# A change to a kernel

A Trainium2 kernel in Tile. Each change is traced through the code before it is run; then its result is given, and at the end why.

## The inputs

From the reference program:

~~~python
D_MODEL = 1024
BATCH = 1
SEQ = 2048
DEPTH = 2
N_A_LAYERS = DEPTH // 2
N_B_LAYERS = DEPTH - N_A_LAYERS
GLA_HEADS = 4
GLA_KEY_DIM = D_MODEL // 2
GLA_VAL_DIM = D_MODEL
GLA_HEAD_K = GLA_KEY_DIM // GLA_HEADS
GLA_HEAD_V = GLA_VAL_DIM // GLA_HEADS
GLA_GATE_RANK = 16
GLA_GATE_NORMALIZER = 16.0
GLA_CHUNK = 64
GLA_SPLITS = [GLA_KEY_DIM, 2 * GLA_KEY_DIM, 2 * GLA_KEY_DIM + GLA_VAL_DIM, 2 * GLA_KEY_DIM + 2 * GLA_VAL_DIM]
GLA_IN_DIM = 2 * GLA_KEY_DIM + 2 * GLA_VAL_DIM + GLA_GATE_RANK
SB_HEADS = 16
SB_HEAD_DIM = D_MODEL // SB_HEADS
SB_WIDTH = SB_HEADS * SB_HEAD_DIM
SB_QBLOCK = 128
RMS_EPS = 1e-6
kernel_name = 'yoco_gla_stickbreaking_adaln'
_first_inputs = setup_inputs
_narrow_inputs = setup_inputs
~~~

The reference program's inputs, by name, type and shape:

~~~text
x: float32 [1, 2048, 1024]
c: float32 [1, 1024]
norm_gain: float32 [2, 1024]
w_ada: float32 [2, 1024, 3072]
b_ada: float32 [2, 3072]
gla_w_in: float32 [1, 1024, 3088]
gla_w_gk2: float32 [1, 16, 512]
gla_b_gk: float32 [1, 512]
gla_o_gain: float32 [1, 256]
gla_w_out: float32 [1, 1024, 1024]
kv_gain: float32 [1024]
kv_w_ada: float32 [1024, 2048]
kv_b_ada: float32 [2048]
w_kv: float32 [1024, 2048]
sb_w_in: float32 [1, 1024, 2048]
sb_w_out: float32 [1, 1024, 1024]
final_gain: float32 [1024]
~~~

## The kernel

This version passes the check below. Lines that stand in the diff are not repeated here, as marked.

~~~python
from contextlib import ExitStack
import numpy as np
import concourse.bass as bass
import concourse.tile as tile
from concourse import mybir
from concourse._compat import with_exitstack
F32 = mybir.dt.float32
F32R = mybir.dt.float32r
AF = mybir.ActivationFunctionType
ALU = mybir.AluOpType
PSUM = bass.MemoryType.PSUM
DRAM = bass.MemoryType.DRAM
P = 128
D = 1024
KT = D // P
SEQ = 2048
TG = 512
NG = SEQ // TG
GH = 4
GV = 256
SBP = 8
EPS = 1e-6
GN = 16.0
QS = 128.0 ** -0.5
SCALE_B = 64.0 ** -0.5
@with_exitstack
def yoco_kernel(ctx: ExitStack, tc: tile.TileContext, I: dict, O: dict):
    nc = tc.nc
# ... lines 29 to 41 stand in the diff
    def t4(name, shape, dt=F32):
        return m4.tile(shape, dt, tag="m4", name=name)
    def tact(name):
# ... lines 45 to 50 stand in the diff
                            fill=0.0, base=0, channel_multiplier=1)
    mean_d = cpool.tile([P, P], F32, tag="mean_d", name="mean_d")
    nc.vector.memset(mean_d, 1.0 / D)
    mean_v = cpool.tile([P, P], F32, tag="mean_v", name="mean_v")
    nc.vector.memset(mean_v, 1.0 / GV)
    ones = cpool.tile([P, 1], F32, tag="ones", name="ones")
    nc.vector.memset(ones, 1.0)
    epsc = cpool.tile([P, 1], F32, tag="epsc", name="epsc")
    nc.vector.memset(epsc, EPS)
    def vec(name, n):
        t = cpool.tile([P, n], F32, tag=name, name=f"v_{name}")
        nc.sync.dma_start(t, I[name])
        return t
    c_col = vec("c", KT)
    s_col = cpool.tile([P, KT], F32, tag="s_col", name="s_col")
    nc.scalar.activation(s_col, c_col, AF.Sigmoid)
    nc.vector.tensor_tensor(s_col, s_col, c_col, op=ALU.mult)
    b_ada = vec("b_ada", 48)
    norm_gain = vec("norm_gain", 16)
    kv_b_ada = vec("kv_b_ada", 16)
    kv_gain = vec("kv_gain", KT)
# ... lines 72 to 112 stand in the diff
        r = t2(f"r_{name}")
        q = t2(f"rq_{name}")
        nc.scalar.activation(r, ms, AF.Ln, bias=epsc)
        nc.scalar.activation(r, r, AF.Exp, scale=-0.5)
        nc.scalar.activation(q, r, AF.Square)
        nc.vector.scalar_tensor_tensor(q, ms, epsc, q, op0=ALU.add, op1=ALU.mult)
        nc.vector.tensor_scalar(q, q, -0.5, 1.5, op0=ALU.mult, op1=ALU.add)
        nc.vector.tensor_tensor(r, r, q, op=ALU.mult)
        return r
    def sumsq(name, xs):
        acc = t2(f"ss_{name}")
        for i, x in enumerate(xs):
            if i == 0:
                nc.scalar.activation(acc, x, AF.Square)
            else:
                s = t2(f"sq_{name}_{i}")
                nc.scalar.activation(s, x, AF.Square)
                nc.vector.tensor_tensor(acc, acc, s, op=ALU.add)
        return acc
    def split(dst, src):
        nc.scalar.activation(dst[:, 0], src, AF.Copy)
# ... lines 134 to 139 stand in the diff
                raw = wraw.tile([P, D], F32, tag="wraw", name=f"wa_{name}_{j}_{kt}")
                nc.sync.dma_start(raw, w[kt * P:(kt + 1) * P, (j0 + j) * D:(j0 + j + 1) * D])
                s = s_col[:, kt:kt + 1]
                if kt == 0:
# ... lines 144 to 155 stand in the diff
        return a, cond[:, 0:8]
# ... lines 157 to 163 stand in the diff
            t = t4(f"x_{g}_{i}", [P, 2, TG])
# ... lines 165 to 176 stand in the diff
            xn = t2(f"xn_{g}_{kt}")
            nc.vector.tensor_tensor(xn, xs[kt], r, op=ALU.mult)
            nc.scalar.activation(xn, xn, AF.Identity, bias=b[:, kt:kt + 1], scale=a[:, kt:kt + 1])
            split(h, xn)
            hs.append(h)
        return hs
    masks = t4("masks", [P, 2, TG])
    nc.gpsimd.memset(masks, 1.0)
    nc.gpsimd.memset(masks[:, 0].rearrange("p (c t) -> p c t", t=64)[:, :, 0:1], 0.0)
    nc.gpsimd.memset(masks[:, 1].rearrange("p (c t) -> p c t", t=128)[:, :, 0:1], 0.0)
    state = t4("state", [P, GH, GV])
    nc.gpsimd.memset(state, 0.0)
    lrw = cpool.tile([P, KT, 32], F32R, tag="lrw", name="lrw")
    gk2 = cpool.tile([32, 512], F32, tag="gk2", name="gk2")
    def gate_weights():
        raw = m2.tile([P, KT, 16], F32, tag="m2", name="lrw_raw")
        nc.sync.dma_start(raw, I["w_lr"])
        nc.scalar.activation(lrw[:, :, 0:16], raw, AF.Copy)
# ... lines 195 to 387 stand in the diff
        nc.vector.scalar_tensor_tensor(L.k[B, 0], pk[A], bk[A], L.k[A, 0].bitcast(F32),
# ... lines 389 to 405 stand in the diff
        L.v = t4(f"v2_{n}", [P, 4, 2, 2, 64], F32R)
# ... lines 407 to 499 stand in the diff
        for f in range(KT):
# ... lines 501 to 515 stand in the diff
def _blocks(w, n):
    w = np.asarray(w)
    return np.ascontiguousarray(w.reshape(KT, P, w.shape[1] // n, n).transpose(2, 1, 0, 3))
def _pair(a, b, n=P):
    return np.ascontiguousarray(np.concatenate([_blocks(a, n), _blocks(b, n)], axis=3))
def layout(inp):
    inp = {k: np.asarray(v) for k, v in inp.items()}
    wi = inp["gla_w_in"][0]
    kd = 512
    return {
        "x": np.ascontiguousarray(inp["x"][0].reshape(NG, TG, KT, P).transpose(0, 3, 2, 1)),
        "c": _col(inp["c"]),
        "b_ada": _col(inp["b_ada"]),
        "norm_gain": _col(inp["norm_gain"]),
        "kv_b_ada": _col(inp["kv_b_ada"]),
        "kv_gain": _col(inp["kv_gain"]),
        "final_gain": _col(inp["final_gain"]),
        "b_gk": _col(inp["gla_b_gk"]),
        "o_gain": _col(inp["gla_o_gain"]),
        "w_ada": inp["w_ada"],
        "kv_w_ada": inp["kv_w_ada"],
        "w_kq": _pair(wi[:, kd:2 * kd], wi[:, 0:kd]),
        "w_v": _blocks(wi[:, 2 * kd:2 * kd + D], 256),
        "w_g": _blocks(wi[:, 2 * kd + D:2 * kd + 2 * D], 256),
        "w_lr": _blocks(wi[:, 2 * kd + 2 * D:], 16)[0],
        "w_gk2": inp["gla_w_gk2"][0],
        "w_out0": _blocks(inp["gla_w_out"][0], 256),
        "w_kv": _pair(inp["w_kv"][:, :D], inp["w_kv"][:, D:]),
        "w_qg": _pair(inp["sb_w_in"][0][:, :D], inp["sb_w_in"][0][:, D:]),
        "w_out1": _blocks(inp["sb_w_out"][0], 256),
    }
def kernel(**inputs):
    import concourse.bacc as _bacc
    from concourse.bass_utils import run_bass_kernel_spmd as _run
    nc = _bacc.Bacc("TRN2", target_bir_lowering=False, num_devices=1)
    arrays, I = {}, {}
    for name, a in layout(inputs).items():
        arrays[f"in_{name}_dram"] = a = np.ascontiguousarray(a)
        I[name] = nc.dram_tensor(f"in_{name}_dram", a.shape, mybir.dt.from_np(a.dtype), kind="ExternalInput").ap()
    O = {"y": nc.dram_tensor("out_y_dram", (NG, P, KT, TG), F32, kind="ExternalOutput").ap()}
    with tile.TileContext(nc) as tc:
        yoco_kernel(tc, I, O)
    r = _run(nc, [arrays], core_ids=[0])
    y = r.results[0]["out_y_dram"]
    return np.ascontiguousarray(y.transpose(0, 3, 2, 1).reshape(1, SEQ, D))
~~~

## The check

Each version is built for the chip and then run in the instruction-level simulator with its race detector on. The run must end, and the outputs must be finite and agree with the reference within bounds. A version can fail by a data race, a semaphore race, a deadlock, NaN or inf, wrong values, a read of memory that it has not written, or a refusal by the build. The simulator fills memory that was never written with NaN and refuses most reads of bytes that still belong to an earlier tile. Tile gives a tile its slot at its first write; tiles of one tag take their slots in the order in which the code first writes them, while other ready work may be reordered; a deadlock over slots is found when the kernel is built.

## Change 1, to the kernel above

~~~diff
--- before.py
+++ after.py
@@ -29,13 +29,13 @@
     cpool = ctx.enter_context(tc.tile_pool(name="cpool", bufs=1))
     act = ctx.enter_context(tc.tile_pool(name="act", bufs=14))
     wraw = ctx.enter_context(tc.tile_pool(name="wraw", bufs=3))
-    wsp = ctx.enter_context(tc.tile_pool(name="wsp", bufs=10))
+    wsp = ctx.enter_context(tc.tile_pool(name="wsp", bufs=12))
     m4 = ctx.enter_context(tc.tile_pool(name="m4", bufs=12))
-    m2 = ctx.enter_context(tc.tile_pool(name="m2", bufs=20))
+    m2 = ctx.enter_context(tc.tile_pool(name="m2", bufs=18))
     pl = ctx.enter_context(tc.tile_pool(name="pl", bufs=2, space=PSUM))
-    pz = ctx.enter_context(tc.tile_pool(name="pz", bufs=3, space=PSUM))
+    pz = ctx.enter_context(tc.tile_pool(name="pz", bufs=2, space=PSUM))
     pw = ctx.enter_context(tc.tile_pool(name="pw", bufs=2, space=PSUM))
-    po = ctx.enter_context(tc.tile_pool(name="po", bufs=1, space=PSUM))
+    po = ctx.enter_context(tc.tile_pool(name="po", bufs=2, space=PSUM))
     dram = ctx.enter_context(tc.tile_pool(name="dram", bufs=1, space=DRAM))
     def t2(name, dt=F32):
         return m2.tile([P, TG], dt, tag="m2", name=name)
@@ -45,6 +45,7 @@
         return act.tile([P, 2, TG], F32R, tag="act", name=name)
     def bank(pool, name):
         return pool.tile([P, 512], F32, tag=pool.name, name=name)
+    ctx.enter_context(tc.manual_schedule(engines={mybir.EngineType.PE}))
     ident = cpool.tile([P, P], F32, tag="ident", name="ident")
     nc.gpsimd.memset(ident, 1.0)
     nc.gpsimd.affine_select(ident, ident, pattern=[[-1, P]], compare_op=ALU.is_equal,
@@ -72,41 +73,56 @@
     final_gain = vec("final_gain", KT)
     b_gk = vec("b_gk", GH)
     o_gain = vec("o_gain", 2)
-    def load_w(name, src, scale=None, bias_acc=None):
+    mods = {}
+    def load_half(name, src, hf):
+        raw = wraw.tile([P, 4, 256], F32, tag="wraw", name=f"wr_{name}_{hf}")
+        nc.sync.dma_start(raw, src[:, 4 * hf:4 * hf + 4, :])
+        hi = wsp.tile([P, 4, 256], F32R, tag="wsp", name=f"wh_{name}_{hf}")
+        lo = wsp.tile([P, 4, 256], F32R, tag="wsp", name=f"wl_{name}_{hf}")
+        return raw, hi, lo
+    def load_split(name, src):
         out = []
         for hf in range(2):
-            raw = wraw.tile([P, 4, 256], F32, tag="wraw", name=f"wr_{name}_{hf}")
-            nc.sync.dma_start(raw, src[:, 4 * hf:4 * hf + 4, :])
-            hi = wsp.tile([P, 4, 256], F32R, tag="wsp", name=f"wh_{name}_{hf}")
-            lo = wsp.tile([P, 4, 256], F32R, tag="wsp", name=f"wl_{name}_{hf}")
-            if scale is None:
-                nc.scalar.activation(hi, raw, AF.Copy)
-                nc.vector.tensor_tensor(lo, raw, hi.bitcast(F32), op=ALU.subtract)
-            else:
-                acc, shift = bias_acc
-                for j in range(4):
-                    kt = 4 * hf + j
-                    s = scale[:, kt:kt + 1]
-                    nc.scalar.activation(hi[:, j], raw[:, j], AF.Copy, scale=s)
-                    nc.vector.scalar_tensor_tensor(lo[:, j], raw[:, j], s, hi[:, j].bitcast(F32),
-                                                   op0=ALU.mult, op1=ALU.subtract)
-                    b = shift[:, kt:kt + 1]
-                    if kt == 0:
-                        nc.vector.tensor_scalar(acc, raw[:, j], b, None, op0=ALU.mult)
-                    else:
-                        nc.vector.scalar_tensor_tensor(acc, raw[:, j], b, acc,
-                                                       op0=ALU.mult, op1=ALU.add)
+            raw, hi, lo = load_half(name, src, hf)
+            nc.scalar.activation(hi, raw, AF.Copy)
+            nc.vector.tensor_tensor(lo, raw, hi.bitcast(F32), op=ALU.subtract)
+            out += [(hi[:, j], lo[:, j]) for j in range(4)]
+        return out
+    def load_scaled(name, src, out, mod, acc):
+        a, b = mod
+        for hf in range(2):
+            raw, hi, lo = load_half(name, src, hf)
+            out += [(hi[:, j], lo[:, j]) for j in range(4)]
             for j in range(4):
-                out.append((hi[:, j], lo[:, j]))
-        return out
-    def mm3(out, w, blk, x, n=KT):
-        for kt in range(n):
+                kt = 4 * hf + j
+                s = a[:, kt:kt + 1]
+                nc.scalar.activation(hi[:, j], raw[:, j], AF.Copy, scale=s)
+                nc.vector.scalar_tensor_tensor(lo[:, j], raw[:, j], s, hi[:, j].bitcast(F32),
+                                               op0=ALU.mult, op1=ALU.subtract)
+                s = b[:, kt:kt + 1]
+                if kt == 0:
+                    nc.vector.tensor_scalar(acc, raw[:, j], s, None, op0=ALU.mult)
+                else:
+                    nc.vector.scalar_tensor_tensor(acc, raw[:, j], s, acc, op0=ALU.mult, op1=ALU.add)
+                yield
+    def mm3(out, w, blk, x, order=range(KT), first=True, last=True):
+        end = len(order) - 1
+        for i, kt in enumerate(order):
             hi, lo = w[kt]
             hi = hi[:, blk * P:(blk + 1) * P]
             lo = lo[:, blk * P:(blk + 1) * P]
-            nc.tensor.matmul(out, hi, x[kt][:, 0], start=kt == 0, stop=False)
+            nc.tensor.matmul(out, hi, x[kt][:, 0], start=first and i == 0, stop=False)
             nc.tensor.matmul(out, hi, x[kt][:, 1], start=False, stop=False)
-            nc.tensor.matmul(out, lo, x[kt][:, 0], start=False, stop=kt == n - 1)
+            nc.tensor.matmul(out, lo, x[kt][:, 0], start=False, stop=last and i == end)
+            yield
+    def run(gen):
+        for _ in gen:
+            pass
+    def alongside(main, side, every=1):
+        for i, _ in enumerate(main):
+            if i % every == every - 1:
+                next(side, None)
+        run(side)
     def rstd(name, sq, mean):
         ms = bank(po, f"ms_{name}")
         nc.tensor.matmul(ms, mean, sq, start=True, stop=True)
@@ -134,6 +150,7 @@
         nc.vector.tensor_tensor(dst[:, 1], src, dst[:, 0].bitcast(F32), op=ALU.subtract)
     def ada(name, w, b, j0, n):
         cond = cpool.tile([P, 8 * n], F32, tag=f"cond_{name}", name=f"cond_{name}")
+        mods[name] = cond
         for j in range(n):
             acc = t4(f"aa_{name}_{j}", [P, D])
             for kt in range(KT):
@@ -144,12 +161,13 @@
                     nc.vector.tensor_scalar(acc, raw, s, None, op0=ALU.mult)
                 else:
                     nc.vector.scalar_tensor_tensor(acc, raw, s, acc, op0=ALU.mult, op1=ALU.add)
+                yield
             pc = bank(pl, f"pc_{name}_{j}")
             for f in range(8):
                 nc.tensor.matmul(pc[:, f:f + 1], acc[:, f * P:(f + 1) * P], ones, start=True, stop=True)
             nc.vector.tensor_tensor(cond[:, 8 * j:8 * j + 8], pc[:, 0:8],
                                     b[:, 8 * (j0 + j):8 * (j0 + j) + 8], op=ALU.add)
-        return cond
+            yield
     def modulation(name, gain, cond):
         a = cpool.tile([P, KT], F32, tag=f"a_{name}", name=f"a_{name}")
         nc.vector.scalar_tensor_tensor(a, cond[:, 8:16], 1.0, gain, op0=ALU.add, op1=ALU.mult)
@@ -157,7 +175,6 @@
     x1_d = [dram.tile([P, KT, TG], F32, tag=f"x1_{g}", name=f"x1_{g}") for g in range(NG)]
     xn_d = [dram.tile([P, KT, 2, TG], F32, tag=f"xn_{g}", name=f"xn_{g}") for g in range(NG)]
     og_d = [dram.tile([P, SBP, TG], F32, tag=f"og_{g}", name=f"og_{g}") for g in range(NG)]
-    mods = {}
     def load_x(g):
         xs = []
         for i in range(4):
@@ -165,12 +182,8 @@
             nc.sync.dma_start(t, I["x"][g][:, 2 * i:2 * i + 2, :])
             xs += [t[:, 0], t[:, 1]]
         return xs
-    def normed(g, xs):
-        r = rstd(f"x{g}", sumsq(f"x{g}", xs), mean_d)
-        if g == 0:
-            cond = ada("l0", I["w_ada"][0], b_ada, 0, 2)
-            mods["l0"] = modulation("l0", norm_gain[:, 0:8], cond)
-        a, b = mods["l0"]
+    def modulated(g, xs, r):
+        a, b = mods["l0m"]
         hs = []
         for kt in range(KT):
             h = tact(f"h_{g}_{kt}")
@@ -195,193 +208,273 @@
         nc.vector.tensor_tensor(lrw[:, :, 16:32], raw, lrw[:, :, 0:16].bitcast(F32), op=ALU.subtract)
         nc.sync.dma_start(gk2[0:16], I["w_gk2"])
         nc.sync.dma_start(gk2[16:32], I["w_gk2"])
-    def gla_gate(g, hs):
-        pr = bank(pl, f"plr_{g}")
+    def gate_low_rank(T):
+        pr = bank(po, f"plr_{T.g}")
         for kt in range(KT):
-            nc.tensor.matmul(pr[0:32], lrw[:, kt], hs[kt][:, 0], start=kt == 0, stop=False)
-            nc.tensor.matmul(pr[0:32], lrw[:, kt], hs[kt][:, 1], start=False, stop=kt == KT - 1)
-        lr = t2(f"lr_{g}")
-        nc.vector.tensor_copy(lr[0:32], pr[0:32])
-        return lr
-    def gla_head(g, h, hs, lr):
-        u = bank(pz, f"u_{g}_{h}")
-        nc.tensor.matmul(u, gk2[:, h * P:(h + 1) * P], lr[0:32], start=True, stop=True)
+            nc.tensor.matmul(pr[0:32], lrw[:, kt], T.hs[kt][:, 0], start=kt == 0, stop=False)
+            nc.tensor.matmul(pr[0:32], lrw[:, kt], T.hs[kt][:, 1], start=False, stop=kt == KT - 1)
+        T.lr = t2(f"lr_{T.g}")
+        nc.vector.tensor_copy(T.lr[0:32], pr[0:32])
+    def gate(T, h):
+        n = f"{T.g}_{h}"
+        u = bank(po, f"u_{n}")
+        nc.tensor.matmul(u, gk2[:, h * P:(h + 1) * P], T.lr[0:32], start=True, stop=True)
         bg = b_gk[:, h:h + 1]
-        gk = t2(f"gk_{g}_{h}")
-        e = t2(f"e_{g}_{h}")
+        gk = t2(f"gk_{n}")
+        e = t2(f"e_{n}")
         nc.vector.tensor_scalar(gk, u, bg, 0.0, op0=ALU.add, op1=ALU.min)
         nc.scalar.activation(e, u, AF.Abs, bias=bg)
         nc.scalar.activation(e, e, AF.Exp, scale=-1.0)
         nc.scalar.activation(e, e, AF.Ln, bias=1.0)
         nc.vector.tensor_tensor(gk, gk, e, op=ALU.subtract)
         b64 = e
-        b128 = t2(f"b128_{g}_{h}")
+        b128 = t2(f"b128_{n}")
         nc.vector.tensor_tensor_scan(b64, masks[:, 0], gk, 0.0, ALU.mult, ALU.add)
         nc.vector.tensor_tensor_scan(b128, masks[:, 1], gk, 0.0, ALU.mult, ALU.add)
         b64c = b64.rearrange("p (c t) -> p c t", t=64)
         b128c = b128.rearrange("p (c t) -> p c t", t=128)
-        wkq = load_w(f"kq{g}_{h}", I["w_kq"][h])
-        wv = load_w(f"v{g}_{h}", I["w_v"][h])
-        pk = bank(pl, f"pk_{g}_{h}")
-        mm3(pk, wkq, 0, hs)
-        bl = m2.tile([P, 8], F32, tag="bl", name=f"bl_{g}_{h}", bufs=2)
+        bl = m2.tile([P, 8], F32, tag="bl", name=f"bl_{n}", bufs=2)
         nc.vector.tensor_scalar(bl[:, 0:4], b128c[:, :, 127], 1.0 / GN, None, op0=ALU.mult)
         nc.vector.tensor_scalar(bl[:, 4:8], b64c[:, 0::2, 63], 1.0 / GN, None, op0=ALU.mult)
-        ke = gk
-        nc.scalar.activation(ke, b64, AF.Exp, scale=-1.0 / GN)
-        kf = t2(f"kf_{g}_{h}")
-        kn = t2(f"kn_{g}_{h}")
+        G = Piece()
+        G.ke, G.kf, G.kn, G.qe, G.qf = gk, t2(f"kf_{n}"), t2(f"kn_{n}"), b64, b128
+        nc.scalar.activation(G.ke, b64, AF.Exp, scale=-1.0 / GN)
         for s in range(4):
-            nc.scalar.activation(kf[:, s * P:(s + 1) * P], b128[:, s * P:(s + 1) * P], AF.Exp,
+            nc.scalar.activation(G.kf[:, s * P:(s + 1) * P], b128[:, s * P:(s + 1) * P], AF.Exp,
                                  bias=bl[:, s:s + 1], scale=-1.0 / GN)
-            nc.scalar.activation(kn[:, s * 64:(s + 1) * 64], b64c[:, 2 * s, :], AF.Exp,
+            nc.scalar.activation(G.kn[:, s * 64:(s + 1) * 64], b64c[:, 2 * s, :], AF.Exp,
                                  bias=bl[:, 4 + s:5 + s], scale=-1.0 / GN)
-        qe = b64
-        qf = b128
-        nc.scalar.activation(qe, b64, AF.Exp, scale=1.0 / GN)
-        nc.scalar.activation(qf, b128, AF.Exp, scale=1.0 / GN)
-        dec = m2.tile([P, 4], F32, tag="dec", name=f"dec_{g}_{h}", bufs=2)
-        nc.scalar.activation(dec, bl[:, 0:4], AF.Exp)
-        nc.vector.tensor_tensor(ke, pk, ke, op=ALU.mult)
-        nc.vector.tensor_tensor(kf, pk, kf, op=ALU.mult)
-        nc.vector.tensor_tensor(kn[:, 0:256].rearrange("p (c t) -> p c t", t=64),
-                                pk.rearrange("p (c t) -> p c t", t=64)[:, 0::2, :],
-                                kn[:, 0:256].rearrange("p (c t) -> p c t", t=64), op=ALU.mult)
-        pq = bank(pl, f"pq_{g}_{h}")
-        mm3(pq, wkq, 1, hs)
-        nc.vector.scalar_tensor_tensor(qe, pq, QS, qe, op0=ALU.mult, op1=ALU.mult)
-        nc.vector.scalar_tensor_tensor(qf, pq, QS, qf, op0=ALU.mult, op1=ALU.mult)
-        v = t4(f"v_{g}_{h}", [P, 4, GV])
+        nc.scalar.activation(G.qe, b64, AF.Exp, scale=1.0 / GN)
+        nc.scalar.activation(G.qf, b128, AF.Exp, scale=1.0 / GN)
+        G.dec = m2.tile([P, 4], F32, tag="dec", name=f"dec_{n}", bufs=3)
+        nc.scalar.activation(G.dec, bl[:, 0:4], AF.Exp)
+        T.G[h] = G
+    def qkv(T, h):
+        n = f"{T.g}_{h}"
+        G = T.G[h]
+        wv = load_split(f"v{n}", I["w_v"][h])
+        wkq = load_split(f"kq{n}", I["w_kq"][h])
+        G.v = t4(f"v_{n}", [P, 4, GV])
         for half in range(2):
-            pv = bank(pl, f"pv_{g}_{h}_{half}")
+            pv = bank(pl, f"pv_{n}_{half}")
             for s in range(2):
                 tb = 2 * half + s
                 o = pv[:, s * GV:(s + 1) * GV]
                 for kt in range(KT):
                     hi, lo = wv[kt]
-                    xh = hs[kt][:, 0, tb * P:(tb + 1) * P]
-                    xl = hs[kt][:, 1, tb * P:(tb + 1) * P]
+                    xh = T.hs[kt][:, 0, tb * P:(tb + 1) * P]
+                    xl = T.hs[kt][:, 1, tb * P:(tb + 1) * P]
                     nc.tensor.matmul(o, xh, hi, start=kt == 0, stop=False)
                     nc.tensor.matmul(o, xh, lo, start=False, stop=False)
                     nc.tensor.matmul(o, xl, hi, start=False, stop=kt == KT - 1)
-            nc.scalar.activation(v[:, 2 * half:2 * half + 2], pv, AF.Copy)
-        psc = bank(pw, f"psc_{g}_{h}")
+                    if kt % 2:
+                        yield
+            nc.scalar.activation(G.v[:, 2 * half:2 * half + 2], pv, AF.Copy)
+        pk = bank(pl, f"pk_{n}")
+        yield from mm3(pk, wkq, 0, T.hs)
+        nc.vector.tensor_tensor(G.ke, pk, G.ke, op=ALU.mult)
+        kn = G.kn[:, 0:256].rearrange("p (c t) -> p c t", t=64)
+        nc.vector.tensor_tensor(kn, pk.rearrange("p (c t) -> p c t", t=64)[:, 0::2, :], kn, op=ALU.mult)
+        nc.vector.tensor_tensor(G.kf, pk, G.kf, op=ALU.mult)
+        pq = bank(pl, f"pq_{n}")
+        yield from mm3(pq, wkq, 1, T.hs)
+        nc.vector.scalar_tensor_tensor(G.qe, pq, QS, G.qe, op0=ALU.mult, op1=ALU.mult)
+        nc.vector.scalar_tensor_tensor(G.qf, pq, QS, G.qf, op0=ALU.mult, op1=ALU.mult)
+    def gla(T, h):
+        n = f"{T.g}_{h}"
+        G = T.G.pop(h)
+        psc = bank(pw, f"psc_{n}")
         for s in range(4):
             c0 = s * P
-            nc.tensor.matmul(psc[:, c0:c0 + P], ke[:, c0:c0 + P], qe[:, c0:c0 + P], start=True, stop=True)
-            nc.tensor.matmul(psc[0:64, c0 + 64:c0 + P], kn[:, s * 64:(s + 1) * 64],
-                             qe[:, c0 + 64:c0 + P], start=True, stop=True)
-        sc = t2(f"sc_{g}_{h}")
+            nc.tensor.matmul(psc[:, c0:c0 + P], G.ke[:, c0:c0 + P], G.qe[:, c0:c0 + P], start=True, stop=True)
+            nc.tensor.matmul(psc[0:64, c0 + 64:c0 + P], G.kn[:, s * 64:(s + 1) * 64],
+                             G.qe[:, c0 + 64:c0 + P], start=True, stop=True)
+            yield
+        sc = t2(f"sc_{n}")
         nc.scalar.activation(sc, psc, AF.Copy)
         sc3 = sc.rearrange("p (c t) -> p c t", t=P)
         nc.gpsimd.affine_select(sc3, sc3, pattern=[[0, 4], [1, P]], compare_op=ALU.is_ge,
                                 fill=0.0, base=0, channel_multiplier=-1)
-        pkt = bank(pw, f"pkt_{g}_{h}")
+        pkt = bank(pw, f"pkt_{n}")
         for s in range(4):
-            nc.tensor.transpose(pkt[:, s * P:(s + 1) * P], kf[:, s * P:(s + 1) * P], ident)
-        kt_ = t2(f"kft_{g}_{h}")
-        nc.vector.tensor_copy(kt_, pkt)
-        pos = [bank(pz, f"po_{g}_{h}_{v2}") for v2 in range(2)]
+            nc.tensor.transpose(pkt[:, s * P:(s + 1) * P], G.kf[:, s * P:(s + 1) * P], ident)
+        kft = t2(f"kft_{n}")
+        nc.vector.tensor_copy(kft, pkt)
+        yield
+        yield
+        yield
+        pos = [bank(pz, f"po_{n}_{v2}") for v2 in range(2)]
         st = state[:, h]
         for s in range(4):
             for v2 in range(2):
                 o = pos[v2][:, s * P:(s + 1) * P]
-                nc.tensor.matmul(o, v[:, s, v2 * P:(v2 + 1) * P], sc[:, s * P:(s + 1) * P],
+                nc.tensor.matmul(o, G.v[:, s, v2 * P:(v2 + 1) * P], sc[:, s * P:(s + 1) * P],
                                  start=True, stop=False)
-                nc.tensor.matmul(o, st[:, v2 * P:(v2 + 1) * P], qf[:, s * P:(s + 1) * P],
+                nc.tensor.matmul(o, st[:, v2 * P:(v2 + 1) * P], G.qf[:, s * P:(s + 1) * P],
                                  start=False, stop=True)
-            pst = bank(pw, f"pst_{g}_{h}_{s}")
-            nc.tensor.matmul(pst[:, 0:GV], kt_[:, s * P:(s + 1) * P], v[:, s], start=True, stop=True)
-            nc.vector.scalar_tensor_tensor(st, st, dec[:, s:s + 1], pst[:, 0:GV],
+            pst = bank(pw, f"pst_{n}_{s}")
+            nc.tensor.matmul(pst[:, 0:GV], kft[:, s * P:(s + 1) * P], G.v[:, s], start=True, stop=True)
+            nc.vector.scalar_tensor_tensor(st, st, G.dec[:, s:s + 1], pst[:, 0:GV],
                                            op0=ALU.mult, op1=ALU.add)
-        r = rstd(f"o{g}_{h}", sumsq(f"o{g}_{h}", pos), mean_v)
-        on = t4(f"on_{g}_{h}", [P, 2, TG])
+            yield
+            yield
+        ss = sumsq(f"o{n}", pos)
+        yield
+        yield
+        yield
+        yield
+        r = rstd(f"o{n}", ss, mean_v)
+        on = t4(f"on_{n}", [P, 2, TG])
         for v2 in range(2):
             nc.vector.scalar_tensor_tensor(on[:, v2], pos[v2], o_gain[:, v2:v2 + 1], r,
                                            op0=ALU.mult, op1=ALU.mult)
-        return on
-    def gla_out_gate(g, h, hs, on):
-        wg = load_w(f"g{g}_{h}", I["w_g"][h])
-        ogs = []
+        T.on[h] = on
+        yield
+    def out_gate(T, h):
+        n = f"{T.g}_{h}"
+        wg = load_split(f"g{n}", I["w_g"][h])
         for v2 in range(2):
-            pg = bank(pl, f"pg_{g}_{h}_{v2}")
-            mm3(pg, wg, v2, hs)
-            sg = t2(f"sg_{g}_{h}_{v2}")
+            pg = bank(pl, f"pg_{n}_{v2}")
+            yield from mm3(pg, wg, v2, T.hs)
+            sg = t2(f"sg_{n}_{v2}")
             nc.scalar.activation(sg, pg, AF.Sigmoid)
             nc.vector.tensor_tensor(sg, pg, sg, op=ALU.mult)
+            T.sg[h, v2] = sg
+    def gated(T, h):
+        on = T.on.pop(h)
+        for v2 in range(2):
+            sg = T.sg.pop((h, v2))
             nc.vector.tensor_tensor(sg, on[:, v2], sg, op=ALU.mult)
-            og = tact(f"og_{g}_{h}_{v2}")
+            og = tact(f"og_{T.g}_{h}_{v2}")
             split(og, sg)
-            ogs.append(og)
-        return ogs
-    def gla_out(g, ogs):
-        if g == 0:
-            mods["g0"] = ada("g0", I["w_ada"][0], b_ada, 2, 1)
-        gate = mods["g0"]
-        x1s = []
+            T.og.append(og)
+    def out_proj(T):
+        g = T.g
+        gt = mods["g0"]
+        T.x1 = []
         for fp in range(4):
-            w = load_w(f"o{g}_{fp}", I["w_out0"][fp])
+            w = load_split(f"o{g}_{fp}", I["w_out0"][fp])
             x1 = t4(f"x1_{g}_{fp}", [P, 2, TG])
             nc.sync.dma_start(x1, I["x"][g][:, 2 * fp:2 * fp + 2, :])
             for j in range(2):
                 f = 2 * fp + j
                 py = bank(pl, f"py_{g}_{f}")
-                mm3(py, w, j, ogs)
-                nc.vector.scalar_tensor_tensor(x1[:, j], py, gate[:, f:f + 1], x1[:, j],
+                yield from mm3(py, w, j, T.og)
+                nc.vector.scalar_tensor_tensor(x1[:, j], py, gt[:, f:f + 1], x1[:, j],
                                                op0=ALU.mult, op1=ALU.add)
-                x1s.append(x1[:, j])
+                T.x1.append(x1[:, j])
             nc.sync.dma_start(x1_d[g][:, 2 * fp:2 * fp + 2, :], x1)
-        r = rstd(f"y{g}", sumsq(f"y{g}", x1s), mean_d)
+    def normed_out(T):
+        g = T.g
+        ss = sumsq(f"y{g}", T.x1)
+        for _ in range(16):
+            yield
+        r = rstd(f"y{g}", ss, mean_d)
         for f in range(KT):
-            nc.vector.tensor_tensor(x1s[f], x1s[f], r, op=ALU.mult)
+            nc.vector.tensor_tensor(T.x1[f], T.x1[f], r, op=ALU.mult)
             xn = tact(f"x1n_{g}_{f}")
-            split(xn, x1s[f])
+            split(xn, T.x1[f])
             nc.sync.dma_start(xn_d[g][:, f], xn.bitcast(F32))
-    def layer0():
-        hs = normed(0, load_x(0))
-        gate_weights()
-        for g in range(NG):
-            lr = gla_gate(g, hs)
-            ons = [gla_head(g, h, hs, lr) for h in range(GH)]
-            ogs = []
-            for h in range(GH):
-                ogs += gla_out_gate(g, h, hs, ons[h])
-            gla_out(g, ogs)
-            if g == 1:
-                cond = ada("kv", I["kv_w_ada"], kv_b_ada, 0, 2)
-                mods["kv"] = modulation("kv", kv_gain, cond)
-            if g == 2:
-                cond = ada("l1", I["w_ada"][1], b_ada[:, 24:48], 0, 3)
-                mods["l1"] = modulation("l1", norm_gain[:, 8:16], cond)
-                mods["g1"] = cond[:, 16:24]
-            if g + 1 < NG:
-                hs = normed(g + 1, load_x(g + 1))
+            yield
     class Piece:
         pass
-    def pair_weights(p):
+    def start_group(g):
+        T = Piece()
+        T.g, T.G, T.on, T.sg, T.og = g, {}, {}, {}, []
+        T.x = load_x(g)
+        T.ss = sumsq(f"x{g}", T.x)
+        return T
+    def chain(*gens):
+        for x in gens:
+            yield from x
+    def call(f, *a):
+        f(*a)
+        yield
+    def layer0():
+        T = start_group(0)
+        r = rstd("x0", T.ss, mean_d)
+        gate_weights()
+        run(ada("l0", I["w_ada"][0], b_ada, 0, 2))
+        mods["l0m"] = modulation("l0", norm_gain[:, 0:8], mods["l0"])
+        T.hs = modulated(0, T.x, r)
+        after = iter(())
+        slow = chain(ada("g0", I["w_ada"][0], b_ada, 2, 1))
+        for g in range(NG):
+            gate_low_rank(T)
+            gate(T, 0)
+            alongside(qkv(T, 0), chain(after, call(gate, T, 1)), 1)
+            for h in range(1, GH):
+                side = chain(gla(T, h - 1), call(gate, T, h + 1) if h + 1 < GH else ())
+                alongside(qkv(T, h), side, 1)
+                alongside(out_gate(T, h - 1), slow if g else chain(slow), 1 if g else 1)
+                gated(T, h - 1)
+            side = gla(T, GH - 1)
+            if g + 1 < NG:
+                N = start_group(g + 1)
+            alongside(out_gate(T, GH - 1), side, 1)
+            gated(T, GH - 1)
+            if g + 1 < NG:
+                r = rstd(f"x{g + 1}", N.ss, mean_d)
+                N.hs = modulated(g + 1, N.x, r)
+            run(out_proj(T))
+            after = normed_out(T)
+            if g == 0:
+                slow = ada("kv", I["kv_w_ada"], kv_b_ada, 0, 2)
+            if g == 1:
+                mods["kvm"] = modulation("kv", kv_gain, mods["kv"])
+                slow = ada("l1", I["w_ada"][1], b_ada[:, 24:48], 0, 3)
+            if g == 2:
+                mods["l1m"] = modulation("l1", norm_gain[:, 8:16], mods["l1"])
+                mods["g1"] = mods["l1"][:, 16:24]
+                slow = iter(())
+            if g + 1 < NG:
+                T = N
+        run(after)
+    A, B = slice(0, 64), slice(64, 128)
+    def new_weights(p):
         W = Piece()
-        accs = [m2.tile([P, 256], F32, tag="wacc", name=f"wacc_{p}_{i}", bufs=2) for i in range(2)]
-        W.kv = load_w(f"kv{p}", I["w_kv"][p], mods["kv"][0], (accs[0], mods["kv"][1]))
-        W.qg = load_w(f"qg{p}", I["w_qg"][p], mods["l1"][0], (accs[1], mods["l1"][1]))
+        W.acc = t2(f"wacc_{p}").rearrange("p (i f) -> p i f", i=2)
+        W.w, W.bias = {}, None
+        return W
+    def pair_weights(p, W, i):
+        which, m = (("w_kv", "kvm"), ("w_qg", "l1m"))[i]
+        W.w[which] = []
+        return load_scaled(f"{which}{p}", I[which][p], W.w[which], mods[m], W.acc[:, i])
+    def pair_bias(p, W):
         pb = bank(pl, f"pb_{p}")
         W.bias = m2.tile([P, 4], F32, tag="wbias", name=f"wbias_{p}", bufs=2)
         for i in range(4):
-            nc.tensor.matmul(pb[:, i:i + 1], accs[i // 2][:, (i % 2) * P:(i % 2 + 1) * P], ones,
+            nc.tensor.matmul(pb[:, i:i + 1], W.acc[:, i // 2, (i % 2) * P:(i % 2 + 1) * P], ones,
                              start=True, stop=True)
         nc.vector.tensor_copy(W.bias, pb[:, 0:4])
-        return W
-    def pair_linear(p, g, W, prev):
+    LIN_STEPS = 4 * KT + 1
+    def pair_linear(p, g, W, Ls):
         L = Piece()
+        prev = Ls[g - 1] if g else None
+        Ls.append(L)
         xs = []
         for kt in range(KT):
             x = tact(f"xb_{p}_{g}_{kt}")
             nc.sync.dma_start(x.bitcast(F32), xn_d[g][:, kt])
             xs.append(x)
         n = f"{p}_{g}"
+        pv = bank(pl, f"lv_{n}")
+        yield from mm3(pv, W.w["w_kv"], 1, xs)
+        if W.bias is None:
+            pair_bias(p, W)
         bk, bv, bq, bgt = [W.bias[:, i:i + 1] for i in range(4)]
-        A, B = slice(0, 64), slice(64, 128)
+        vt = t2(f"vt_{n}")
+        nc.scalar.activation(vt, pv, AF.Identity, bias=bv)
+        L.last = m2.tile([P, 1], F32, tag="vlast", name=f"vl_{n}", bufs=2)
+        nc.gpsimd.tensor_copy(L.last, vt[:, TG - 1:TG])
+        dv = t2(f"dv_{n}")
+        nc.vector.tensor_tensor(dv[:, 1:], vt[:, 1:], vt[:, 0:TG - 1], op=ALU.subtract)
+        if prev is None:
+            nc.gpsimd.tensor_copy(dv[:, 0:1], vt[:, 0:1])
+        else:
+            nc.gpsimd.tensor_tensor(dv[:, 0:1], vt[:, 0:1], prev.last, op=ALU.subtract)
         pk = bank(pl, f"lk_{n}")
-        mm3(pk, W.kv, 0, xs)
+        yield from mm3(pk, W.w["w_kv"], 0, xs)
         L.k = t4(f"k_{n}", [P, 2, TG], F32R)
         nc.scalar.activation(L.k[A, 0], pk[A], AF.Identity, bias=bk[A])
         nc.scalar.activation(L.k[B, 1], pk[B], AF.Identity, bias=bk[B])
@@ -389,17 +482,18 @@
                                        op0=ALU.add, op1=ALU.subtract)
         nc.vector.scalar_tensor_tensor(L.k[A, 1], pk[B], bk[B], L.k[B, 1].bitcast(F32),
                                        op0=ALU.add, op1=ALU.subtract)
-        pv = bank(pl, f"lv_{n}")
-        mm3(pv, W.kv, 1, xs)
-        vt = m2.tile([P, TG + 1], F32, tag="vt", name=f"vt_{n}", bufs=2)
-        nc.scalar.activation(vt[:, 1:], pv, AF.Identity, bias=bv)
-        if prev is None:
-            nc.gpsimd.memset(vt[:, 0:1], 0.0)
-        else:
-            nc.gpsimd.tensor_copy(vt[:, 0:1], prev.vt[:, TG:TG + 1])
-        L.vt = vt
-        dv = t2(f"dv_{n}")
-        nc.vector.tensor_tensor(dv, vt[:, 1:], vt[:, 0:TG], op=ALU.subtract)
+        pq = bank(pl, f"lq_{n}")
+        yield from mm3(pq, W.w["w_qg"], 0, xs)
+        L.q = t4(f"q_{n}", [P, 2, TG], F32R)
+        L.ql = t2(f"ql_{n}", F32R)
+        nc.scalar.activation(L.q[A, 0], pq[A], AF.Identity, bias=bq[A])
+        nc.scalar.activation(L.q[B, 1], pq[B], AF.Identity, bias=bq[B])
+        nc.gpsimd.dma_start(L.q[B, 0].bitcast(F32), L.q[A, 0].bitcast(F32))
+        nc.gpsimd.dma_start(L.q[A, 1].bitcast(F32), L.q[B, 1].bitcast(F32))
+        nc.vector.scalar_tensor_tensor(L.ql[A], pq[A], bq[A], L.q[A, 0].bitcast(F32),
+                                       op0=ALU.add, op1=ALU.subtract)
+        nc.vector.scalar_tensor_tensor(L.ql[B], pq[B], bq[B], L.q[B, 1].bitcast(F32),
+                                       op0=ALU.add, op1=ALU.subtract)
         pd = bank(pl, f"pd_{n}")
         for s in range(4):
             nc.tensor.transpose(pd[:, s * P:(s + 1) * P], dv[:, s * P:(s + 1) * P], ident)
@@ -407,93 +501,97 @@
         pd4 = pd.rearrange("p (s h d) -> p s h d", s=4, h=2)
         nc.scalar.activation(L.v[:, :, :, 0], pd4, AF.Copy)
         nc.vector.tensor_tensor(L.v[:, :, :, 1], pd4, L.v[:, :, :, 0].bitcast(F32), op=ALU.subtract)
-        pq = bank(pl, f"lq_{n}")
-        mm3(pq, W.qg, 0, xs)
-        L.q = t4(f"q_{n}", [P, 2, TG], F32R)
-        L.ql = t2(f"ql_{n}", F32R)
-        nc.scalar.activation(L.q[A, 0], pq[A], AF.Identity, bias=bq[A])
-        nc.scalar.activation(L.q[B, 1], pq[B], AF.Identity, bias=bq[B])
-        nc.scalar.activation(L.q[B, 0], pq[A], AF.Identity, bias=bq[A])
-        nc.scalar.activation(L.q[A, 1], pq[B], AF.Identity, bias=bq[B])
-        nc.vector.scalar_tensor_tensor(L.ql[A], pq[A], bq[A], L.q[A, 0].bitcast(F32),
-                                       op0=ALU.add, op1=ALU.subtract)
-        nc.vector.scalar_tensor_tensor(L.ql[B], pq[B], bq[B], L.q[B, 1].bitcast(F32),
-                                       op0=ALU.add, op1=ALU.subtract)
+        yield
         pg = bank(pl, f"lg_{n}")
-        mm3(pg, W.qg, 1, xs)
+        yield from mm3(pg, W.w["w_qg"], 1, xs)
         L.g = t2(f"g_{n}")
         nc.scalar.activation(L.g, pg, AF.Sigmoid, bias=bgt)
         nc.vector.scalar_tensor_tensor(L.g, pg, bgt, L.g, op0=ALU.add, op1=ALU.mult)
-        return L
-    def attention(p, g, Ls):
-        L = Ls[g]
-        og = t2(f"oB_{p}_{g}")
-        for h in range(2):
+    class Unit:
+        def __init__(self, p, g, h, c, Ls, before):
+            self.p, self.g, self.h, self.c = p, g, h, c
+            self.Ls, self.before = Ls, before
+            self.diag = c == g
+            self.n = f"{p}_{g}_{h}_{c}"
+            self.S, self.split = [], []
+        def scores(self, tb):
+            L, h, diag = self.Ls[self.g], self.h, self.diag
+            k = self.Ls[self.c].k
+            mine = slice(64 * h, 64 * h + 64)
+            w = (tb + 1) * P if diag else TG
+            tcol = slice(tb * P, (tb + 1) * P)
+            z = bank(pz, f"z_{self.n}_{tb}")[:, 0:w]
+            nc.tensor.matmul(z, L.q[:, h, tcol], k[:, h, 0:w], start=True, stop=False)
+            nc.tensor.matmul(z, L.ql[mine, tcol], k[mine, h, 0:w], start=False, stop=True)
+            s_ = t2(f"S_{self.n}_{tb}")
+            s = s_[:, 0:w]
+            nc.scalar.activation(s, z, AF.Sigmoid, scale=SCALE_B)
+            nc.scalar.activation(z, z, AF.Sigmoid, scale=-SCALE_B)
+            if diag:
+                nc.gpsimd.affine_select(s[:, w - P:], s[:, w - P:], pattern=[[-1, P]],
+                                        compare_op=ALU.is_gt, fill=0.0, base=0, channel_multiplier=1)
+            nc.vector.tensor_tensor_scan(s[:, ::-1], z[:, ::-1], s[:, ::-1],
+                                         0.0 if diag else self.before.S[tb][:, 0:1], ALU.mult, ALU.add)
+            self.S.append(s_)
+        def turn(self, sb):
+            t0 = sb if self.diag else 0
+            pt = bank(pw, f"pt_{self.n}_{sb}")
+            for tb in range(t0, 4):
+                nc.tensor.transpose(pt[:, tb * P:(tb + 1) * P], self.S[tb][:, sb * P:(sb + 1) * P], ident)
+            hi = t2(f"sh_{self.n}_{sb}", F32R)[:, t0 * P:]
+            lo = t2(f"sl_{self.n}_{sb}", F32R)[:, t0 * P:]
+            nc.scalar.activation(hi, pt[:, t0 * P:], AF.Copy)
+            nc.vector.tensor_tensor(lo, pt[:, t0 * P:], hi.bitcast(F32), op=ALU.subtract)
+            self.split.append((hi, lo))
+        def values(self, sb):
+            if self.diag and sb == 0:
+                self.o = bank(po, f"o_{self.n}")
+            elif sb == 0:
+                self.o = self.before.o
+            t0 = sb if self.diag else 0
+            o = self.o[:, t0 * P:]
+            v = self.Ls[self.c].v[:, sb, self.h].rearrange("p a d -> p (a d)")
+            hi, lo = self.split[sb]
+            nc.tensor.matmul(o, v, hi, start=self.diag and sb == 0, stop=False)
+            nc.tensor.matmul(o, v, lo, start=False, stop=self.c == 0 and sb == 3)
+            if self.c == 0 and sb == 3:
+                self.finish()
+        def finish(self):
+            p, g, h = self.p, self.g, self.h
+            L = self.Ls[g]
             mine = slice(64 * h, 64 * h + 64)
             other = slice(64 - 64 * h, 128 - 64 * h)
-            po_ = bank(po, f"o_{p}_{g}_{h}")
-            prev = None
-            for c in range(g, -1, -1):
-                n = f"{p}_{g}_{h}_{c}"
-                diag = c == g
-                S = []
-                for tb in range(4):
-                    w = (tb + 1) * P if diag else TG
-                    tcol = slice(tb * P, (tb + 1) * P)
-                    z = bank(pz, f"z_{n}_{tb}")
-                    nc.tensor.matmul(z[:, 0:w], L.q[:, h, tcol], Ls[c].k[:, h, 0:w], start=True, stop=False)
-                    nc.tensor.matmul(z[:, 0:w], L.ql[mine, tcol], Ls[c].k[mine, h, 0:w], start=False, stop=True)
-                    s = t2(f"S_{n}_{tb}")
-                    nc.scalar.activation(s[:, 0:w], z[:, 0:w], AF.Sigmoid, scale=SCALE_B)
-                    nc.scalar.activation(z[:, 0:w], z[:, 0:w], AF.Sigmoid, scale=-SCALE_B)
-                    if diag:
-                        nc.gpsimd.affine_select(s[:, w - P:w], s[:, w - P:w], pattern=[[-1, P]],
-                                                compare_op=ALU.is_gt, fill=0.0, base=0,
-                                                channel_multiplier=1)
-                    nc.vector.tensor_tensor_scan(s[:, 0:w][:, ::-1], z[:, 0:w][:, ::-1], s[:, 0:w][:, ::-1],
-                                                 0.0 if diag else prev[tb][:, 0:1], ALU.mult, ALU.add)
-                    S.append(s)
-                prev = S
-                for sb in range(4):
-                    t0 = sb if diag else 0
-                    w0 = t0 * P
-                    pt = bank(pw, f"pt_{n}_{sb}")
-                    for tb in range(t0, 4):
-                        nc.tensor.transpose(pt[:, tb * P:(tb + 1) * P], S[tb][:, sb * P:(sb + 1) * P], ident)
-                    hi = t2(f"sh_{n}_{sb}", F32R)
-                    lo = t2(f"sl_{n}_{sb}", F32R)
-                    nc.scalar.activation(hi[:, w0:], pt[:, w0:], AF.Copy)
-                    nc.vector.tensor_tensor(lo[:, w0:], pt[:, w0:], hi[:, w0:].bitcast(F32), op=ALU.subtract)
-                    vv = Ls[c].v[:, sb, h].rearrange("p a d -> p (a d)")
-                    first = diag and sb == 0
-                    last = c == 0 and sb == 3
-                    nc.tensor.matmul(po_[:, w0:], vv, hi[:, w0:], start=first, stop=False)
-                    nc.tensor.matmul(po_[:, w0:], vv, lo[:, w0:], start=False, stop=last)
+            if h == 0:
+                L.o = t2(f"oB_{p}_{g}")
             tmp = t2(f"ot_{p}_{g}_{h}")
-            nc.scalar.activation(tmp[mine], po_[other], AF.Copy)
-            nc.vector.tensor_tensor(og[mine], po_[mine], tmp[mine], op=ALU.add)
-        nc.vector.tensor_tensor(og, og, L.g, op=ALU.mult)
-        nc.sync.dma_start(og_d[g][:, p], og)
+            nc.scalar.activation(tmp[mine], self.o[other], AF.Copy)
+            nc.vector.tensor_tensor(L.o[mine], self.o[mine], tmp[mine], op=ALU.add)
+            if h == 1:
+                nc.vector.tensor_tensor(L.o, L.o, L.g, op=ALU.mult)
+                nc.sync.dma_start(og_d[g][:, p], L.o)
+    FINAL_STEPS = 64
     def final(g):
-        gate = mods["g1"]
+        gt = mods["g1"]
         ogs = []
-        for i in range(4):
-            raw = t4(f"ogr_{g}_{i}", [P, 2, TG])
-            nc.sync.dma_start(raw, og_d[g][:, 2 * i:2 * i + 2, :])
-            for j in range(2):
-                og = tact(f"ogs_{g}_{i}_{j}")
-                split(og, raw[:, j])
-                ogs.append(og)
+        for i in range(SBP):
+            raw = t2(f"ogr_{g}_{i}")
+            nc.sync.dma_start(raw, og_d[g][:, i, :])
+            og = tact(f"ogs_{g}_{i}")
+            split(og, raw)
+            ogs.append(og)
         x2s = []
         for fp in range(4):
-            w = load_w(f"f{g}_{fp}", I["w_out1"][fp])
-            x2 = t4(f"x2_{g}_{fp}", [P, 2, TG])
+            w = load_split(f"f{g}_{fp}", I["w_out1"][fp])
+            x2 = act.tile([P, 2, TG], F32, tag="act", name=f"x2_{g}_{fp}")
             nc.sync.dma_start(x2, x1_d[g][:, 2 * fp:2 * fp + 2, :])
+            pys = [bank(pl, f"pf_{g}_{2 * fp + j}") for j in range(2)]
+            for hf in range(2):
+                for j in range(2):
+                    yield from mm3(pys[j], w, j, ogs, range(4 * hf, 4 * hf + 4), hf == 0, hf == 1)
             for j in range(2):
                 f = 2 * fp + j
-                py = bank(pl, f"pf_{g}_{f}")
-                mm3(py, w, j, ogs)
-                nc.vector.scalar_tensor_tensor(x2[:, j], py, gate[:, f:f + 1], x2[:, j],
+                py = pys[j]
+                nc.vector.scalar_tensor_tensor(x2[:, j], py, gt[:, f:f + 1], x2[:, j],
                                                op0=ALU.mult, op1=ALU.add)
                 x2s.append(x2[:, j])
         r = rstd(f"f{g}", sumsq(f"f{g}", x2s), mean_d)
@@ -501,15 +599,66 @@
             nc.vector.scalar_tensor_tensor(x2s[f], x2s[f], final_gain[:, f:f + 1], r,
                                            op0=ALU.mult, op1=ALU.mult)
             nc.sync.dma_start(O["y"][g][:, f, :], x2s[f])
+    LAG_T, LAG_V = 4 + 1, 1
+    def layer1():
+        Ls = {p: [] for p in range(SBP)}
+        Ws = {0: new_weights(0)}
+        for i in range(2):
+            run(pair_weights(0, Ws[0], i))
+        run(pair_linear(0, 0, Ws[0], Ls[0]))
+        turns, values = [], []
+        def step(gens, at):
+            for f in gens:
+                gen, n, f0, f1 = f[:4]
+                want = min(n, int(n * (at - f0) / (f1 - f0) + 1e-6))
+                while f[4] < want:
+                    next(gen, None)
+                    f[4] += 1
+        for p in range(SBP):
+            for g in range(NG):
+                units = []
+                for h in range(2):
+                    before = None
+                    for c in range(g, -1, -1):
+                        before = Unit(p, g, h, c, Ls[p], before)
+                        units.append(before)
+                fill = []
+                if g + 1 < NG:
+                    fill.append([pair_linear(p, g + 1, Ws[p], Ls[p]), LIN_STEPS, 0, 1, 0])
+                elif p + 1 < SBP:
+                    fill.append([pair_weights(p + 1, Ws[p + 1], 1), KT, 0, 0.4, 0])
+                    fill.append([pair_linear(p + 1, 0, Ws[p + 1], Ls[p + 1]), LIN_STEPS, 0, 1, 0])
+                if g == 2 and p + 1 < SBP:
+                    Ws[p + 1] = new_weights(p + 1)
+                    fill.append([pair_weights(p + 1, Ws[p + 1], 0), KT, 0.5, 1, 0])
+                if p == SBP - 1 and g:
+                    fill.append([final(g - 1), FINAL_STEPS, 0, 1, 0])
+                steps = [(u, j) for u in units for j in range(4)]
+                for i, (u, j) in enumerate(steps):
+                    u.scores(j)
+                    turns.append((u, j))
+                    step(fill, (i + 0.5) / len(steps))
+                    if len(values) > LAG_V:
+                        v = values.pop(0)
+                        v[0].values(v[1])
+                    step(fill, (i + 1) / len(steps))
+                    if len(turns) > LAG_T:
+                        t = turns.pop(0)
+                        t[0].turn(t[1])
+                        values.append(t)
+                for f in fill:
+                    run(f[0])
+        while turns or values:
+            if turns:
+                t = turns.pop(0)
+                t[0].turn(t[1])
+                values.append(t)
+            if len(values) > (LAG_V if turns else 0):
+                v = values.pop(0)
+                v[0].values(v[1])
+        run(final(NG - 1))
     layer0()
-    for p in range(SBP):
-        W = pair_weights(p)
-        Ls = []
-        for g in range(NG):
-            Ls.append(pair_linear(p, g, W, Ls[-1] if Ls else None))
-            attention(p, g, Ls)
-            if p == SBP - 1:
-                final(g)
+    layer1()
 def _col(a):
     a = np.asarray(a).reshape(-1)
     return np.ascontiguousarray(a.reshape(-1, P).T)
~~~

### Trace

1. The hunks in order, without judgement.
- Pools: `wsp` 10 to 12, `m2` 20 to 18, `pz` 3 to 2, `po` 1 to 2. `act` stays at `bufs=14`, `m4` at 12, `pl` and `pw` at 2.
- `tc.manual_schedule(engines={mybir.EngineType.PE})` is entered, so TensorE's instructions keep the order of the code.
- `load_w` becomes `load_split` and the generator `load_scaled`; `mm3` becomes a generator with `order`, `first`, `last`; `run` and `alongside` interleave generators.
- `ada` yields; `normed` becomes `modulated`; `gla_head` splits into `gate`, `qkv`, `gla`; `layer0` interleaves heads.
- Weight bias sums move into one `m2` tile, `W.acc`; `pair_linear` becomes a generator with v first; two q copies become DMAs; `vt` moves to tag `m2`.
- Attention becomes `Unit` with `scores`, `turn`, `values`, `finish`, and queues that lag.
- `final` becomes a generator, with `x2` now in tag `act`; `layer1` runs it as filler beside attention.

2. PSUM: 2+2+2+2 = 8 one-bank tiles, and the partition has 8 banks of 2 KiB, so it fits exactly. SBUF in bytes: `act` 14·4096 = 57344, `wraw` 12288, `wsp` 49152, `m4` 49152, `m2` 36864; sum 204800. The `cpool` tiles are three of 512, `lrw` 1024, `gk2` 2048 and small vectors, about 5.5 KB, and the small `m2` tags add under 300. That is near 210500 against about 208 KiB. The old version held 4096 less in `m2` and `wsp` terms, but also about 6 KB of `wacc` and `vt`; the new total is the lower one. Space closes.

3. Operands of the new q copies: `nc.gpsimd.dma_start(L.q[B, 0].bitcast(F32), L.q[A, 0].bitcast(F32))` moves fp32 to fp32 between SBUF halves, with no cast and no PSUM. Source and destination slices are disjoint. `nc.gpsimd.tensor_copy(L.last, vt[:, TG - 1:TG])` is SBUF only. Legal.

4. Layer 0, tag `act`: does it stay within 14? Before the last head, 8 `h` tiles and 6 `og` tiles make 14. `gated(T, GH - 1)` adds two after `out_gate(T, GH - 1)` has made the last reads of `T.hs`, so those can come free. Then `N.hs = modulated(...)` wants 8 beside 8 `og`, which is 16. The last two `h` tiles wait for `og` releases. Those come from `run(out_proj(T))`, whose matmuls stand before `gate_low_rank` on TensorE, and `out_proj` takes no `act` slot. The wait therefore resolves.

5. Layer 1, tag `m2`, by steps. `turns` pops once its length exceeds 5, so turn t runs at step t+5 and its values at t+7. At step 4 of a g=0 round: S tiles 4+4+1 = 9, two split pairs = 4, the previous group's `L.g` and `oB` = 2, the current `ql` and `g` = 2, and `dv` = 1. The sum is 18, exactly `bufs=18`. At step 4 of g=3: 9+4+2+2 plus `W.acc` = 18. No overflow is found in these counts.

6. `pair_bias` timing. In g=3 there are 32 steps. `pair_linear(p + 1, 0)` has `LIN_STEPS` 33; its ninth advance passes the first `mm3` and runs `pair_bias`. At step 8, second fill, at = 9/32, and int(33·0.28125) = 9. For `[pair_weights(p + 1, Ws[p + 1], 1), KT, 0, 0.4, 0]`, int(8·0.28125/0.4) = 5. So only kt 0 to 4 have entered `W.acc[:, 1]` when `pair_bias` reads it. The q and gate biases lack three of eight terms for every p from 1 on. That is a wrong-value fault, of a size set by the shift.

7. `final` as filler: who writes `og_d` before it? At p=7, g=1 the filler `final(0)` starts at step 0, where 16 steps give int(64·0.5/16) = 2 advances. The first advance issues `nc.sync.dma_start(raw, og_d[g][:, i, :])` for i = 0..7. The write `nc.sync.dma_start(og_d[g][:, p], L.o)` for p=7, g=0 stands in `finish`, reached by the last g=0 value, seven steps later: step 6 of g=1. In code order the slice 7 of `og_d[0]` is read before anything has written it. This is a read of never-written DRAM, or NaN, if the run gets that far.

8. The same place for tag `act`. At p=7, g=1 the fill list holds `pair_linear(7, 2)` and then `final(0)`. First fill: int(33·0.03125) = 1, so `pair_linear` has created and loaded 8 `xb` tiles. Then `final` creates 8 `ogs` tiles before its first yield. That wants 16 slots of 14, and the four `x2` tiles, also `tag="act"`, come after. Question: can `ogs` 6 and 7 wait as in step 4?

9. Each `xb` tile is last read by `yield from mm3(pg, W.w["w_qg"], 1, xs)`, which starts at the 26th advance of 33, near fraction 0.79. `final` yields 16 per `fp`: hf=0 with j=0 and 1 takes yields 1 to 8 on `ogs[0..3]`, and hf=1, j=0 reads `ogs[4..7]` at yields 9 to 12. The matmul on `ogs[6]` is the eleventh of 64, at fraction 0.17. So on TensorE it stands before every `pg` matmul.

10. The cycle: `ogs_6` needs a slot. All 14 are held by `xb` 0..7 and `ogs` 0..5. `ogs` 0..5 are read again in all four `fp` passes, so they stay. The `xb` tiles come free only after `pg` matmuls, which stand on TensorE behind the matmul that reads `ogs[6]`. That order is fixed by `manual_schedule`, and tiles of one tag take slots in code order, so no other interleaving escapes. Unlike step 4, the release sits behind the waiter. The g=2 round, with `pair_linear(7, 3)` and `final(1)`, again wants more than 14 `act` slots, with a release behind the waiter.

11. Weighing. Three faults stand: the partial bias sum, the early read of `og_d`, and 16 live `act` tiles over 14 slots with TensorE in fixed order. The slot cycle is certain on every schedule and is found at the build, before any simulated read could show the others. The forecast is a deadlock over `act` slots when the kernel is built.

Verdict before the run: it deadlocks (chance of passing: 3 in 100).

### Result

The version deadlocked.

~~~text
DeadlockException: Deadlock detected!
Tile wh_f0_1_0_23474 (needed by I-23476, InstActivation from kernel.py::87) is waiting for a slot of tag 'wsp' of pool 'wsp' (bufs=12); all of that tag's slots are held by wh_f0_0_0_23302, wh_f0_0_1_23308, wh_w_kv7_0_21877, wh_w_kv7_1_22044, wh_w_qg7_0_22212, wh_w_qg7_1_22361, wl_f0_0_0_23303, wl_f0_0_1_23309, wl_w_kv7_0_21878, wl_w_kv7_1_22045, wl_w_qg7_0_22213, wl_w_qg7_1_22362.
Tile wr_f0_2_1_23647 (needed by I-23648, InstDMACopy from kernel.py::79) is waiting for a slot of tag 'wraw' of pool 'wraw' (bufs=3); all of that tag's slots are held by wr_f0_1_0_23472, wr_f0_1_1_23478, wr_f0_2_0_23641.
Tile ogs_0_6_23292 (needed by I-23293, InstActivation from kernel.py::149) is waiting for a slot of tag 'act' of pool 'act' (bufs=14); all of that tag's slots are held by ogs_0_0_23262, ogs_0_1_23267, ogs_0_2_23272, ogs_0_3_23277, ogs_0_4_23282, ogs_0_5_23287, xb_7_2_0_23240, xb_7_2_1_23242, xb_7_2_2_23244, xb_7_2_3_23246, xb_7_2_4_23248, xb_7_2_5_23250, xb_7_2_6_23252, xb_7_2_7_23254.
Tile pf_0_1_23315 (needed by I-23350, InstMatmult from kernel.py::114) is waiting for a slot of tag 'pl' of pool 'pl' (bufs=2); all of that tag's slots are held by lv_7_2_23256, pf_0_0_23314.
If the tiles on a line above must be live at the same time, raise bufs= for their tag or give some of them another tag.
  line 705, in kernel: with tile.TileContext(nc) as tc:
~~~

## Trying a fix

Steps 8 to 10 found this: `ogs_0_6` waits on `act` (bufs=14), held by six `ogs_0_*` and eight `xb_7_2_*` tiles. `pf_0_1`, behind `lv_7_2` and `pf_0_0`, shows the same overlap. Final must follow linear; steps 6 and 7 also need mending.

~~~diff
--- before.py
+++ after.py
@@ -625,7 +625,9 @@
                 fill = []
                 if g + 1 < NG:
-                    fill.append([pair_linear(p, g + 1, Ws[p], Ls[p]), LIN_STEPS, 0, 1, 0])
+                    late = p == SBP - 1 and g > 0
+                    fill.append([pair_linear(p, g + 1, Ws[p], Ls[p]), LIN_STEPS + int(late),
+                                 0, 0.5 if late else 1, 0])
                 elif p + 1 < SBP:
-                    fill.append([pair_weights(p + 1, Ws[p + 1], 1), KT, 0, 0.4, 0])
+                    fill.append([pair_weights(p + 1, Ws[p + 1], 1), KT, 0, 0.25, 0])
                     fill.append([pair_linear(p + 1, 0, Ws[p + 1], Ls[p + 1]), LIN_STEPS, 0, 1, 0])
                 if g == 2 and p + 1 < SBP:
@@ -633,5 +635,5 @@
                     fill.append([pair_weights(p + 1, Ws[p + 1], 0), KT, 0.5, 1, 0])
                 if p == SBP - 1 and g:
-                    fill.append([final(g - 1), FINAL_STEPS, 0, 1, 0])
+                    fill.append([final(g - 1), FINAL_STEPS, 0.5, 1, 0])
                 steps = [(u, j) for u in units for j in range(4)]
                 for i, (u, j) in enumerate(steps):
~~~

The 34th advance ends `pair_linear` and frees its banks before `final` starts, so `act` peaks at 12. The last `og_d` slice is written by step 6, before the midpoint, and all eight bias terms precede `pair_bias`. The risk is `m2`: at p=7, g=2 it reaches exactly 18 at steps 3, 4 and 12 and in the closing norm. `wsp` reaches 12 of 12. Passing is likely, unless a hidden wrong value shows. Chance of passing: 80 in 100.

The patched version passed the check.

The run confirms that `final` in the second half, behind a finished `pair_linear`, builds and passes in the simulator; the patched version was not run on a chip. This cures the fault, but gives up overlap between those generators. At g=3, where no linear step runs, 0.5 is later than the step 6 write needs. No run tested the 0.25 hunk or the late start for `og_d` alone.

## Why change 1 failed

By the code, `manual_schedule` fixes TensorE's order; by the check's description, a tag's tiles take slots in code order. A tile's wait for a slot cannot end if the release depends on a TensorE instruction that stands behind the first one that needs the tile. The PSUM banks close their own cycle sooner: `final` opens its second bank at advance 5, with 5 of the 8 value rounds still behind it. The original kernel called `final(g)` after `attention`, with no linear step interleaved.

On a chip. The build stops while the instructions are being ordered, so no program exists and nothing reaches a chip.

The trace in hindsight. The forecast was right. Steps 8 to 10 decided it, and the message confirms the `act` holders exactly. Missing is the `pl` cycle, which stops TensorE at advance 5, before the matmul on `ogs[6]`; step 2 counted banks but not live tiles.

The build stopped first, so steps 6 and 7 were not run. Recounted, both hold: 5 of 8 bias terms at 9/32, and the read of `og_d` at step 0 against its write at step 6. The patched version removes both: the bias weights end at 0.25, ahead of `pair_bias`, and `final(0)` starts only after 0.5, past step 6.

To carry over. When two generators are interleaved on an engine whose order is fixed, add up the live tiles of both per tag, PSUM tags included. Where a sum exceeds the slots, check that the release each tile waits for does not depend on an instruction of that engine that stands behind the first one that needs the tile.
